# Modulated transformer block with windowed attention, pooling branch and gated output projection

A Trainium2 kernel in Tile, and a series of changes to it. Each change is traced through the code, then its result is given.

The first stage walks eight groups of 512 tokens, normalises and modulates them, and writes the activations, the gates and the pooled branch to DRAM tiles. The attention stage then runs 64 units, one head of one group each: iteration `u` merges `s2_items` of unit `u`, `s1_items` of unit `u + 1`, and projection or output work. Fp32 operands are split into high and low F32R parts for TensorE, while ScalarE and VectorE empty PSUM and, with GpSimd, compute the softmax. Waits come from the reads and writes that the code makes of each tile and from the release of slots that tiles of one tag share. All attention pools must fit together in the 208 KiB per partition that the Trainium skill's page "SBUF — State Buffer" leaves after the DMA scratch.

## The inputs

The reference program's inputs, by name, type and shape:

~~~text
x: float32 [1, 4096, 1024]
c: float32 [1, 1024]
norm_g: float32 [1, 1024]
w_ada: float32 [1, 1024, 3072]
b_ada: float32 [1, 3072]
w_in: float32 [1, 1024, 3072]
q_norm_g: float32 [1, 64]
k_norm_g: float32 [1, 64]
rel_bias: float32 [1, 8, 513]
w_pool: float32 [1, 4, 128, 128]
pool_scale: float32 [1, 512]
w_out: float32 [1, 1024, 1024]
~~~

## The kernel

This version passes the check below.

~~~python
from contextlib import ExitStack
import numpy as np
import concourse.bass as bass
import concourse.tile as tile
from concourse import mybir
from concourse._compat import with_exitstack
from concourse.masks import make_identity
F32 = mybir.dt.float32
F32R = mybir.dt.float32r
BF16 = mybir.dt.bfloat16
I32 = mybir.dt.int32
AF = mybir.ActivationFunctionType
ALU = mybir.AluOpType
AX = mybir.AxisListType
PSUM = bass.MemoryType.PSUM
DRAM = bass.MemoryType.DRAM
P = 128
D = 1024
S = 4096
KT = D // P
SG = 512
NSG = S // SG
NB = SG // P
H = 8
HD = 64
HP = 4
WIN = 640
LOOK = 1
RLB = 2
EPS = 1e-6
NEG = 1e30
C_C, C_NG, C_BA, C_PS, C_GQ, C_GK, C_END = 0, 8, 16, 40, 44, 45, 46
def merge(*lists):
    items = []
    for n, l in enumerate(lists):
        for i, f in enumerate(l):
            items.append(((i + 0.5) / len(l), n, i, f))
    items.sort(key=lambda t: t[:3])
    for t in items:
        t[3]()
@with_exitstack
def block_kernel(ctx, tc, x, xT, par, crow, w_adaT, w_in, w_uT, bias, w_pool, w_out, rcnt, out):
    nc = tc.nc
    ctx.enter_context(nc.allow_non_contiguous_dma(reason="small columns"))
    const = ctx.enter_context(tc.tile_pool(name="const", bufs=1))
    dram = ctx.enter_context(tc.tile_pool(name="dram", bufs=1, space=DRAM))
    w1 = ctx.enter_context(tc.tile_pool(name="w1", bufs=12))
    sh = ctx.enter_context(tc.tile_pool(name="b_h", bufs=3))
    pp = ctx.enter_context(tc.tile_pool(name="pp", bufs=2, space=PSUM))
    hT_d = [dram.tile([NB, P, KT, P], F32, name=f"hT_d{i}") for i in range(NSG)]
    gz_d = [dram.tile([4, P, SG], F32, name=f"gz_d{i}") for i in range(NSG)]
    yT_d = [dram.tile([NB, P, KT, P], F32, name=f"yT_d{i}") for i in range(NSG)]
    rs_d = [dram.tile([1, SG], F32, name=f"rs_d{i}") for i in range(NSG)]
    gate_d = dram.tile([1, D], F32, name="gate_d")
    ident = const.tile([P, P], F32, name="ident")
    make_identity(nc, ident)
    pt = const.tile([P, C_END], F32, name="pt")
    nc.sync.dma_start(pt, par)
    wi = w_in.rearrange("(k p) n -> p k n", p=P)
    xTv = xT.rearrange("(k p) t -> p k t", p=P)
    wo = w_out.rearrange("(k p) n -> p k n", p=P)
    def rsqrt(pool, src, n, inv_n, tag, eng=None):
        v = pool.tile([P, n], F32, name=f"{tag}v", tag=f"{tag}v", bufs=2)
        y = pool.tile([P, n], F32, name=f"{tag}y", tag=f"{tag}y", bufs=2)
        w = pool.tile([P, n], F32, name=f"{tag}w", tag=f"{tag}w", bufs=2)
        nc.vector.tensor_scalar(v, src, inv_n, EPS, op0=ALU.mult, op1=ALU.add)
        nc.vector.tensor_scalar(w.bitcast(I32), v.bitcast(I32), 1, None, op0=ALU.logical_shift_right)
        nc.vector.tensor_scalar(y.bitcast(I32), w.bitcast(I32), -1, 0x5F3759DF, op0=ALU.mult, op1=ALU.add)
        for _ in range(3):
            if eng is not None:
                eng.tensor_tensor(w, y, y, op=ALU.mult)
                eng.tensor_tensor(w, w, v, op=ALU.mult)
                eng.tensor_scalar(w, w, -0.5, 1.5, op0=ALU.mult, op1=ALU.add)
                eng.tensor_tensor(y, w, y, op=ALU.mult)
                continue
            nc.vector.scalar_tensor_tensor(w, y, -0.5, y, op0=ALU.mult, op1=ALU.mult)
            nc.vector.tensor_tensor(w, w, v, op=ALU.mult)
            nc.vector.scalar_tensor_tensor(y, w, 1.5, y, op0=ALU.add, op1=ALU.mult)
        return y
    def split(hi, lo, raw, eng):
        nc.scalar.copy(hi, raw)
        eng.tensor_tensor(lo, raw, hi.bitcast(F32), op=ALU.subtract)
    hq = {}
    NBLK = S // P
    def load_h(src, key, b, half, eng=None):
        sg, i = divmod(b, NB)
        raw = sh.tile([P, 4, P], F32, name="bhr", bufs=2)
        nc.sync.dma_start(raw, src[sg][i, :, half * 4 : half * 4 + 4, :])
        a_ = sh.tile([P, 4, P], F32R, name="bhh")
        l_ = sh.tile([P, 4, P], F32R, name="bhl")
        split(a_, l_, raw, eng or nc.gpsimd)
        for k in range(4):
            hq[key, half * 4 + k] = (a_[:, k, :], l_[:, k, :])
    WB = {}
    def load_wqkv(ph, part, stage, eng):
        q0 = ph * 256
        if part == 0:
            for j in range(KT // 2):
                a_ = w1.tile([P, 2, 512], F32R, name="w")
                b_ = w1.tile([P, 2, 512], F32R, name="w")
                for t in range(2):
                    s_ = stage()
                    r0 = (2 * j + t) * P
                    nc.sync.dma_start(
                        s_.rearrange("p (a n) -> p a n", a=2),
                        w_in[r0 : r0 + P, 0:1024].rearrange("p (a n) -> p a n", a=2)[:, :, q0 : q0 + 256],
                    )
                    split(a_[:, t, :], b_[:, t, :], s_, eng)
                    WB[ph, 0, 2 * j + t] = (a_[:, t, :], b_[:, t, :])
        else:
            for j in range(KT // 4):
                a_ = w1.tile([P, 4, 256], F32R, name="w")
                b_ = w1.tile([P, 4, 256], F32R, name="w")
                for t in range(2):
                    s_ = stage()
                    sv = s_.rearrange("p (a n) -> p a n", a=2)
                    k = 4 * j + 2 * t
                    nc.sync.dma_start(sv, wi[:, k : k + 2, 1024 + q0 : 1280 + q0])
                    split(a_[:, 2 * t : 2 * t + 2, :], b_[:, 2 * t : 2 * t + 2, :], sv, eng)
                    for q in range(2):
                        WB[ph, 1, k + q] = (a_[:, 2 * t + q, :], b_[:, 2 * t + q, :])
    with ExitStack() as ca:
        w2 = ca.enter_context(tc.tile_pool(name="a_w", bufs=12))
        wc = ca.enter_context(tc.tile_pool(name="a_c", bufs=1))
        xp = ca.enter_context(tc.tile_pool(name="a_x", bufs=4))
        hp = ca.enter_context(tc.tile_pool(name="a_h", bufs=9))
        st = ca.enter_context(tc.tile_pool(name="a_st", bufs=2))
        pp2 = ca.enter_context(tc.tile_pool(name="a_pp", bufs=4, space=PSUM))
        ptp = ca.enter_context(tc.tile_pool(name="a_pt", bufs=2, space=PSUM))
        xn, rbs = {}, {}
        def load_x(sg):
            ssq = st.tile([P, NB], F32, name="ssq")
            xs = []
            for b in range(NB):
                xt = xp.tile([P, D], F32, name="xt")
                t0 = sg * SG + b * P
                nc.sync.dma_start(xt, x[t0 : t0 + P, :])
                if sg == 0:
                    junk = xp.tile([P, D], BF16, name="rb", tag="rb", bufs=1)
                else:
                    junk = sh.tile([P, D], BF16, name="bhh", tag="bhh")
                nc.scalar.activation(junk, xt, AF.Square, accum_out=ssq[:, b : b + 1])
                xs.append(xt)
            r = rsqrt(st, ssq, NB, 1.0 / D, "rx")
            if sg == 0:
                for b in range(NB):
                    if b % 2:
                        nc.scalar.activation(xs[b], xs[b], AF.Copy, scale=r[:, b : b + 1])
                    else:
                        nc.vector.tensor_scalar(xs[b], xs[b], r[:, b : b + 1], None, op0=ALU.mult)
                xn[sg] = xs
                return
            nc.sync.dma_start(rs_d[sg].rearrange("o (b p) -> p (o b)", p=P), r)
            rb = xp.tile([P, SG], F32, name="rb", bufs=1)
            nc.sync.dma_start(rb, rs_d[sg].broadcast_to([P, SG]))
            rbs[sg] = rb
        mod = const.tile([P, 24], F32, name="mod")
        gcol = const.tile([P, KT], F32, name="gcol")
        psc = pt[:, C_PS : C_PS + 4]
        cb = wc.tile([P, D], F32, name="cb")
        def ada(pool, n):
            s_ = pool.tile([P, D], F32, name="xt" if pool is xp else "w_s")
            nc.sync.dma_start(s_, w_adaT[n * P : (n + 1) * P, :])
            acc = st.tile([P, 1], F32, name="acc", bufs=4)
            nc.vector.tensor_tensor_reduce(
                out=s_, in0=s_, in1=cb, scale=1.0, scalar=0.0, op0=ALU.mult, op1=ALU.add, accum_out=acc
            )
            nc.vector.tensor_tensor(mod[:, n : n + 1], acc, pt[:, C_BA + n : C_BA + n + 1], op=ALU.add)
        turn = [0]
        def a_stage():
            turn[0] += 1
            t = ("bhh", "bhl")[turn[0] % 2]
            return sh.tile([P, 512], F32, name=t, tag=t)
        G0 = [2560, 1536, 2048]
        WA = {}
        uv = w_uT.rearrange("(g i) k -> i g k", i=P)
        wph = wc.tile([P, 4, P], F32R, name="wph")
        wpl = wc.tile([P, 4, P], F32R, name="wpl")
        def load_wpool():
            s_ = a_stage().rearrange("p (g o) -> p g o", g=4)
            nc.sync.dma_start(s_, w_pool.rearrange("g i o -> i g o"))
            split(wph, wpl, s_, nc.gpsimd)
        WH = {}
        def fold_wu(k):
            j, t = divmod(k, 2)
            if t == 0:
                pool = w1 if j < 2 else w2
                WH[j] = (pool.tile([P, 2, 512], F32R, name="w"), pool.tile([P, 2, 512], F32R, name="w"))
            s_ = a_stage().rearrange("p (g k) -> p g k", g=4)
            nc.sync.dma_start(s_, uv[:, :, k * P : (k + 1) * P])
            a_ = wc.tile([P, 4, P], F32R, name="wuh", bufs=2)
            b_ = wc.tile([P, 4, P], F32R, name="wul", bufs=2)
            split(a_, b_, s_, nc.gpsimd)
            ps = ptp.tile([P, SG], F32, name="xtp")
            for g in range(4):
                o = ps[:, g * P : (g + 1) * P]
                nc.tensor.matmul(o, a_[:, g, :], wph[:, g, :], start=True, stop=False)
                nc.tensor.matmul(o, a_[:, g, :], wpl[:, g, :], start=False, stop=False)
                nc.tensor.matmul(o, b_[:, g, :], wph[:, g, :], start=False, stop=True)
            hi, lo = WH[j][0][:, t, :], WH[j][1][:, t, :]
            split(hi, lo, ps, nc.vector)
            WA[1, k] = (hi, lo)
        def load_wa(g, j):
            pool = w1 if (g == 0 or (g == 1 and j < 2)) else w2
            a_ = pool.tile([P, 2, 512], F32R, name="w")
            b_ = pool.tile([P, 2, 512], F32R, name="w")
            for t in range(2):
                s_ = a_stage()
                nc.sync.dma_start(s_, wi[:, 2 * j + t, G0[g] : G0[g] + 512])
                split(a_[:, t, :], b_[:, t, :], s_, nc.gpsimd if g == 0 else nc.vector)
                WA[g, 2 * j + t] = (a_[:, t, :], b_[:, t, :])
        order = [("zp", g) for g in range(4)] + [("u", g) for g in (3, 2, 1, 0)] + [("za", g) for g in range(4)]
        GI = {"zp": 0, "u": 1, "za": 2}
        hT = {}
        def prep(sg, j):
            xt = xp.tile([P, 2, SG], F32, name="xt")
            nc.sync.dma_start(xt, xTv[:, 2 * j : 2 * j + 2, sg * SG : (sg + 1) * SG])
            for t in range(2):
                k = 2 * j + t
                raw = xt[:, t, :]
                nc.gpsimd.tensor_tensor(raw, raw, rbs[sg], op=ALU.mult)
                nc.vector.tensor_scalar(
                    raw, raw, gcol[:, k : k + 1], mod[:, k : k + 1], op0=ALU.mult, op1=ALU.add
                )
                a_ = hp.tile([P, SG], F32R, name="hhi")
                l_ = hp.tile([P, SG], F32R, name="hlo")
                split(a_, l_, raw, nc.vector)
                nc.sync.dma_start(
                    hT_d[sg][:, :, k, :].rearrange("b p t -> p b t"), raw.rearrange("p (b t) -> p b t", b=NB)
                )
                hT[sg, k] = (a_, l_)
        def trans(sg, k):
            b_ = ptp.tile([P, SG], F32, name="xtp")
            for b in range(NB):
                nc.tensor.transpose(
                    out=b_[:, b * P : (b + 1) * P], in_=xn[sg][b][:, k * P : (k + 1) * P], identity=ident
                )
            raw = sh.tile([P, SG], F32, name="bhr", tag="bhr", bufs=2)
            nc.scalar.activation(
                raw, b_, AF.Identity, scale=gcol[:, k : k + 1], bias=mod[:, k : k + 1]
            )
            a_ = hp.tile([P, SG], F32R, name="hhi")
            l_ = hp.tile([P, SG], F32R, name="hlo")
            split(a_, l_, raw, nc.gpsimd)
            nc.sync.dma_start(
                hT_d[sg][:, :, k, :].rearrange("b p t -> p b t"), raw.rearrange("p (b t) -> p b t", b=NB)
            )
            hT[sg, k] = (a_, l_)
        gzs = {}
        def proj(sg, n, k, ps):
            kind, g = order[n]
            a_, l_ = hT[sg, k]
            wh, wl = WA[GI[kind], k]
            cs = slice(g * P, (g + 1) * P)
            nc.tensor.matmul(ps, wh[:, cs], a_, start=k == 0, stop=False)
            nc.tensor.matmul(ps, wh[:, cs], l_, start=False, stop=False)
            nc.tensor.matmul(ps, wl[:, cs], a_, start=False, stop=k == KT - 1)
        def evac(sg, n, ps):
            kind, g = order[n]
            if kind != "u":
                z_ = wk.tile([P, SG], F32, name="gz", bufs=5)
                nc.scalar.activation(z_, ps, AF.Sigmoid)
                nc.vector.tensor_tensor(z_, z_, ps, op=ALU.mult)
                if kind == "za":
                    nc.sync.dma_start(gz_d[sg][g], z_)
                else:
                    gzs[g] = z_
                return
            u = wk.tile([P, SG + 16], F32, name="u")
            nc.gpsimd.tensor_copy(u[:, 0:16], halo[g])
            nc.scalar.copy(u[:, 16:], ps)
            nc.gpsimd.tensor_copy(halo[g], u[:, SG : SG + 16])
            prev, w = u, 1
            E = SG + 16
            for _ in range(g + 1):
                nx = wk.tile([P, E], F32, name="win")
                lo = 2 * w - 1
                nc.vector.tensor_tensor(nx[:, lo:E], prev[:, lo:E], prev[:, lo - w : E - w], op=ALU.add)
                prev, w = nx, 2 * w
            if sg == 0:
                f = wk.tile([P, 16], F32, name="first")
                nc.vector.tensor_tensor(f, prev[:, 16:32], rc[:, g, :], op=ALU.mult)
            m = prev[:, 16:]
            nc.vector.scalar_tensor_tensor(m, prev[:, 16:], 1.0 / w, u[:, 16:], op0=ALU.mult, op1=ALU.subtract)
            if sg == 0:
                nc.vector.tensor_tensor(m[:, 0:16], f, u[:, 16:32], op=ALU.subtract)
            y = wk.tile([P, SG], F32, name="yp")
            nc.vector.scalar_tensor_tensor(y, m, psc[:, g : g + 1], gzs.pop(g), op0=ALU.mult, op1=ALU.mult)
            store_y(sg, 4 + g, y)
        def store_y(sg, k, y):
            nc.sync.dma_start(
                yT_d[sg][:, :, k, :].rearrange("b p t -> p b t"), y.rearrange("p (b t) -> p b t", b=NB)
            )
        nc.sync.dma_start(cb, crow.broadcast_to([P, D]))
        first = [pp.tile([P, SG], F32, name="ps") for _ in range(2)]
        first += [pp2.tile([P, SG], F32, name="aps") for _ in range(4)]
        with tc.tile_pool(name="a_ada", bufs=4) as ap_:
            ada(ap_, 0)
            ada(ap_, 8)
            with tc.high_priority():
                load_x(0)
            load_wpool()
            for k in range(KT):
                if k % 2 == 0:
                    load_wa(0, k // 2)
                if k > 0:
                    ada(ap_, k)
                    ada(ap_, 8 + k)
                nc.vector.scalar_tensor_tensor(
                    gcol[:, k : k + 1], mod[:, 8 + k : 9 + k], 1.0, pt[:, C_NG + k : C_NG + k + 1],
                    op0=ALU.add, op1=ALU.mult,
                )
                trans(0, k)
                for n in range(4):
                    proj(0, n, k, first[n])
                fold_wu(k)
                for n in range(4, 6):
                    proj(0, n, k, first[n])
        wk = ca.enter_context(tc.tile_pool(name="a_wk", bufs=2))
        rc = wc.tile([P, 4, 16], F32, name="rc")
        nc.sync.dma_start(rc, rcnt)
        halo = [wc.tile([P, 16], F32, name=f"halo{g}") for g in range(4)]
        for g in range(4):
            nc.gpsimd.memset(halo[g], 0.0)
        for sg in range(NSG):
            nxt = sg + 1 < NSG
            for n in range(12):
                if n == 4 and nxt:
                    load_x(sg + 1)
                if sg == 0 and n < 6:
                    ps = first[n]
                    if n >= 2:
                        load_wa(2, n - 2)
                else:
                    ps = pp.tile([P, SG], F32, name="ps") if n % 2 else pp2.tile([P, SG], F32, name="aps")
                    for k in range(KT):
                        proj(sg, n, k, ps)
                        if nxt and n == 11 and k % 2 == 0:
                            prep(sg + 1, k // 2)
                evac(sg, n, ps)
                if not nxt and n == 3:
                    load_wqkv(0, 0, lambda: a_stage(), nc.vector)
                if not nxt and n == 9:
                    for half in range(2):
                        load_h(hT_d, (0, 0), 0, half, nc.vector)
                if not nxt and n == 7:
                    load_wqkv(0, 1, lambda: a_stage(), nc.vector)
            if not nxt:
                for j in range(8):
                    ada(xp, 16 + j)
                nc.sync.dma_start(gate_d.rearrange("o (j p) -> p (o j)", p=P), mod[:, 16:24])
    op = ctx.enter_context(tc.tile_pool(name="b_qk", bufs=6))
    WO = {}
    gate = {}
    def load_wo(n, j, pool, stage):
        a_ = pool.tile([P, 2, 512], F32R, name="w")
        b_ = pool.tile([P, 2, 512], F32R, name="w")
        for t in range(2):
            s_ = stage()
            nc.sync.dma_start(s_, wo[:, 2 * j + t, n * 512 : n * 512 + 512])
            split(a_[:, t, :], b_[:, t, :], s_, nc.gpsimd)
            WO[n, 2 * j + t] = (a_[:, t, :], b_[:, t, :])
    def out_items(key, b, ns, after=None):
        items = []
        hold = {}
        def one(n, k):
            if k == 0:
                hold[n] = pp.tile([P, SG], F32, name="ps")
                if n == ns[0]:
                    xr = hold["x"] = {}
                    for m in ns:
                        xr[m] = op.tile([P, 512], F32, name="qkr")
                        nc.sync.dma_start(xr[m], x[b * P : (b + 1) * P, m * 512 : (m + 1) * 512])
            ps = hold[n]
            a_, l_ = hq[key, k]
            wh, wl = WO[n, k]
            nc.tensor.matmul(ps, a_, wh, start=k == 0, stop=False)
            nc.tensor.matmul(ps, a_, wl, start=False, stop=False)
            nc.tensor.matmul(ps, l_, wh, start=False, stop=k == KT - 1)
            if n == ns[-1] and k in (3, 7) and after is not None:
                load_h(yT_d, *after, k // 4)
            if k == KT - 1:
                ot = op.tile([P, 512], F32, name="qkr")
                nc.vector.tensor_tensor(ot, ps, gate[n], op=ALU.mult)
                xr = hold["x"][n]
                (nc.vector if key[0] != "o" else nc.gpsimd).tensor_tensor(ot, ot, xr, op=ALU.add)
                nc.sync.dma_start(out[b * P : (b + 1) * P, n * 512 : (n + 1) * 512], ot)
        for n in ns:
            for k in range(KT):
                items.append(lambda n=n, k=k: one(n, k))
        return items
    with ExitStack() as cb:
        bp = cb.enter_context(tc.tile_pool(name="b_bias", bufs=1))
        kp = cb.enter_context(tc.tile_pool(name="b_k", bufs=1))
        vp = cb.enter_context(tc.tile_pool(name="b_v", bufs=14))
        qp = cb.enter_context(tc.tile_pool(name="b_q", bufs=2))
        sp = cb.enter_context(tc.tile_pool(name="b_s", bufs=8))
        wk = cb.enter_context(tc.tile_pool(name="b_wk", bufs=2))
        st = cb.enter_context(tc.tile_pool(name="b_st", bufs=4))
        psp = cb.enter_context(tc.tile_pool(name="b_ps", bufs=1, space=PSUM))
        ptp = cb.enter_context(tc.tile_pool(name="b_pt", bufs=3, space=PSUM))
        pop = cb.enter_context(tc.tile_pool(name="b_po", bufs=1, space=PSUM))
        nb = {}
        def load_bias(ph, h):
            t_ = bp.tile([P, WIN], F32, name=f"nb{h}")
            nc.sync.dma_start(t_, bias[ph * HP + h])
            nc.gpsimd.tensor_scalar(t_, t_, -1.0, None, op0=ALU.mult)
            nc.gpsimd.memset(t_[0:64, 576:640], NEG)
            nc.gpsimd.memset(t_[64:128, 0:64], NEG)
            nb[ph, h] = t_
        gqn = bp.tile([P, 1], F32, name="gqn")
        nc.vector.tensor_scalar(gqn, pt[:, C_GQ : C_GQ + 1], -0.125, None, op0=ALU.mult)
        gk = pt[:, C_GK : C_GK + 1]
        ring = [kp.tile([P, 3 * SG], F32R, name=f"kr{h}") for h in range(HP)]
        qlo = [[kp.tile([P, SG], F32R, name=f"ql{h}_{i}") for i in range(2 if h == HP - 1 else 1)] for h in range(HP)]
        for h in range(HP):
            z = slice((1 - h % 2) * HD, (2 - h % 2) * HD)
            for t_ in qlo[h]:
                nc.gpsimd.memset(t_[z].bitcast(F32), 0.0)
        def slot(ph, sg):
            return (ph * NSG + sg) % 3
        Vt, QK, QS, QL = {}, {}, {}, {}
        def proj_items(ph, b, after=None):
            items = []
            hold = {}
            def chunk(c, k):
                if k == 0:
                    hold[c] = pp.tile([P, SG], F32, name="ps")
                ps = hold[c][:, 0:512] if c == 0 else hold[c][:, 0:256]
                a_, l_ = hq[(ph, b), k]
                wh, wl = WB[ph, c, k]
                nc.tensor.matmul(ps, a_, wh, start=k == 0, stop=False)
                nc.tensor.matmul(ps, a_, wl, start=False, stop=False)
                nc.tensor.matmul(ps, l_, wh, start=False, stop=k == KT - 1)
                if k == KT - 1:
                    if c == 0:
                        evac_qk(ps)
                    else:
                        evac_v(ps)
                if c == 1 and k in (3, 7) and after is not None:
                    load_h(*after, k // 4, nc.vector if ph == 0 and b < 5 else None)
            def evac_qk(ps):
                raw = op.tile([P, 512], F32, name="qkr")
                nc.scalar.copy(raw, ps)
                sq = wk.tile([P, 512], F32, name="sq", bufs=1)
                nc.gpsimd.tensor_tensor(sq, raw, raw, op=ALU.mult)
                ssq = st.tile([P, 8], F32, name="ssq")
                nc.vector.tensor_reduce(ssq, sq.rearrange("p (a b) -> p a b", b=HD), axis=AX.X, op=ALU.add)
                r = rsqrt(st, ssq, 8, 1.0 / HD, "rq", nc.gpsimd)
                r3 = raw.rearrange("p (a b) -> p a b", b=HD)
                nc.gpsimd.tensor_tensor(r3, r3, r.unsqueeze(2).broadcast_to([P, 8, HD]), op=ALU.mult)
                QK[ph, b] = raw
            def evac_v(ps):
                v = vp.tile([P, 2, 2, P], F32R, name="v")
                pv = ps.rearrange("p (q e d) -> p q e d", q=2, e=2)
                for e in range(2):
                    hi = v[:, :, e, e * HD : (e + 1) * HD]
                    lo = v[:, :, e, (1 - e) * HD : (2 - e) * HD]
                    split(hi, lo, pv[:, :, e, :], nc.vector)
                Vt[ph, b] = v
            for c in range(2):
                for k in range(KT):
                    items.append(lambda c=c, k=k: chunk(c, k))
            return items
        def tq_items(ph, sg):
            def tq(which, pair):
                ps = ptp.tile([P, SG], F32, name="ptps")
                c0 = which * 256 + pair * P
                for i in range(NB):
                    nc.tensor.transpose(
                        out=ps[:, i * P : (i + 1) * P], in_=QK[ph, sg * NB + i][:, c0 : c0 + P], identity=ident
                    )
                for e in range(2):
                    s0 = slice(e * HD, e * HD + HD)
                    s1 = slice((1 - e) * HD, (1 - e) * HD + HD)
                    if which == 0:
                        qs = qp.tile([P, SG], F32R, name=f"qs{pair}{e}")
                        nc.scalar.activation(qs[s0], ps[s0], AF.Copy, scale=gqn[s0])
                        nc.scalar.activation(qs[s1], ps[s0], AF.Copy, scale=gqn[s0])
                        ql = qlo[2 * pair + e][(ph * NSG + sg) % len(qlo[2 * pair + e])]
                        nc.vector.scalar_tensor_tensor(
                            ql[s0], ps[s0], gqn[s0], qs[s0].bitcast(F32), op0=ALU.mult, op1=ALU.subtract
                        )
                        QL[ph, sg, 2 * pair + e] = ql
                        QS[ph, sg, 2 * pair + e] = qs
                    else:
                        sl = slot(ph, sg) * SG
                        ks = ring[2 * pair + e][:, sl : sl + SG]
                        nc.scalar.activation(ks[s0], ps[s0], AF.Copy, scale=gk[s0])
                        nc.vector.scalar_tensor_tensor(
                            ks[s1], ps[s0], gk[s0], ks[s0].bitcast(F32), op0=ALU.mult, op1=ALU.subtract
                        )
            return [lambda w=w, p=p: tq(w, p) for p in range(2) for w in range(2)]
        Pt, Ot, Ls, rlb = {}, {}, {}, {}
        def s1_items(ph, sg, h):
            def one(i):
                pr, e = divmod(h, 2)
                ps = psp.tile([P, 1024], F32, name="sps")
                qc = slice(i * P, (i + 1) * P)
                sl = slot(ph, sg)
                s0 = i * P
                if sg > 0 and sl > 0:
                    k0 = (sl - 1) * SG + i * P
                    s0 = SG - WIN // 2
                    parts = [(s0, k0, WIN // 2), (SG, k0 + WIN // 2, WIN // 2)]
                else:
                    parts = [(SG, sl * SG, (i + 1) * P)]
                    if sg > 0:
                        parts.insert(0, (i * P, slot(ph, sg - 1) * SG + i * P, SG - i * P))
                ks = ring[h]
                for pos, k0, n in parts:
                    o = ps[:, pos : pos + n]
                    nc.tensor.matmul(o, QS[ph, sg, h][:, qc], ks[:, k0 : k0 + n], start=True, stop=False)
                    nc.tensor.matmul(o, QL[ph, sg, h][:, qc], ks[:, k0 : k0 + n], start=False, stop=True)
                w0 = 0 if sg > 0 else 512 - i * P
                p_ = sp.tile([P, WIN], F32, name="p")
                mx = st.tile([P, 1], F32, name="mx")
                nc.vector.tensor_tensor_reduce(
                    out=p_[:, w0:WIN],
                    in0=ps[:, s0 + w0 : s0 + WIN],
                    in1=nb[ph, h][:, w0:WIN],
                    scale=1.0,
                    scalar=3e38,
                    op0=ALU.add,
                    op1=ALU.min,
                    accum_out=mx,
                )
                if i == 0:
                    Ls[ph, sg, h] = st.tile([P, NB], F32, name="ls")
                ls = Ls[ph, sg, h][:, i : i + 1]
                nc.scalar.activation(p_[:, w0:WIN], p_[:, w0:WIN], AF.Exp, scale=-1.0, bias=mx, accum_out=ls)
                if i == NB - 1:
                    if e == 0:
                        rlb[pr] = wk.tile([P, NB, 2, HD], F32, name="rlx", bufs=1)
                    rl = st.tile([P, NB], F32, name="rl")
                    nc.vector.reciprocal(rl, Ls[ph, sg, h])
                    nc.gpsimd.tensor_copy(rlb[pr][:, :, e, :], rl.unsqueeze(2).broadcast_to([P, NB, HD]))
                Pt[ph, sg, h, i] = p_
            return [lambda i=i: one(i) for i in range(NB)]
        def s2_items(ph, sg, h):
            js = [0, 1, 2, 3] if sg == 0 else [-1, 0, -2, -3, 1, -4, 2, 3]
            pts = {}
            pr, e = divmod(h, 2)
            hold = {}
            def tr(j):
                ilo, ihi = max(j, 0), min(j + 4, 3)
                ps = ptp.tile([P, SG], F32, name="ptps")
                for i in range(ilo, ihi + 1):
                    w = (j - i + 4) * P
                    nc.tensor.transpose(
                        out=ps[:, i * P : (i + 1) * P], in_=Pt[ph, sg, h, i][:, w : w + P], identity=ident
                    )
                r = slice(ilo * P, (ihi + 1) * P)
                a_ = wk.tile([P, SG], F32R, name="pth", bufs=3)
                l_ = wk.tile([P, SG], F32R, name="ptl", bufs=3)
                nc.scalar.copy(a_[:, r], ps[:, r])
                nc.vector.tensor_tensor(l_[:, r], ps[:, r], a_[:, r].bitcast(F32), op=ALU.subtract)
                pts[j] = (a_, l_, r)
            def pv(n):
                j = js[n]
                if n == 0:
                    hold["o"] = pop.tile([P, SG], F32, name="ops")
                o = hold["o"]
                a_, l_, r = pts.pop(j)
                v = Vt[ph, sg * NB + j][:, pr, e, :]
                last = n == len(js) - 1
                nc.tensor.matmul(o[:, r], v, a_[:, r], start=n == 0, stop=False, skip_group_check=True)
                nc.tensor.matmul(o[:, r], v, l_[:, r], start=False, stop=last, skip_group_check=True)
                if last:
                    fin(o)
            def scales():
                gl = hold["g"] = wk.tile([P, SG], F32, name="gzb", bufs=2)
                nc.sync.dma_start(gl, gz_d[sg][ph * 2 + pr])
                ps = ptp.tile([P, SG], F32, name="ptps")
                for i in range(NB):
                    nc.tensor.transpose(
                        out=ps[:, i * P : (i + 1) * P],
                        in_=rlb[pr][:, i].rearrange("p e d -> p (e d)"),
                        identity=ident,
                    )
                nc.vector.tensor_tensor(gl, ps, gl, op=ALU.mult)
            def fin(o):
                if e == 0:
                    Ot[pr] = wk.tile([P, SG], F32, name="osum", bufs=1)
                s0 = slice(e * HD, e * HD + HD)
                s1 = slice((1 - e) * HD, (1 - e) * HD + HD)
                nc.scalar.copy(Ot[pr][s0], o[s1])
                nc.vector.tensor_tensor(Ot[pr][s0], o[s0], Ot[pr][s0], op=ALU.add)
                if e == 1:
                    nc.gpsimd.tensor_tensor(Ot[pr], Ot[pr], hold["g"], op=ALU.mult)
                    store_y(sg, ph * 2 + pr, Ot[pr])
            n = len(js)
            seq = [lambda m=m: tr(js[m]) for m in range(LOOK)]
            for m in range(n):
                if m + LOOK < n:
                    seq.append(lambda m=m: tr(js[m + LOOK]))
                seq.append(lambda m=m: pv(m))
                if e == 1 and m == n // 2 - 1:
                    seq.append(scales)
            return seq
        units = [(ph, sg, h) for ph in range(2) for sg in range(NSG) for h in range(HP)]
        stage = lambda: sh.tile([P, 512], F32, name="bhr", tag="bhr", bufs=2)
        seq = [(ph, b) for ph in range(2) for b in range(NBLK)]
        NOUT = 12
        outs = [("o", b) for b in range(NOUT)]
        chain = [(hT_d, kb, kb[1]) for kb in seq] + [(yT_d, ko, ko[1]) for ko in outs]
        after = {chain[i][1]: chain[i + 1] for i in range(len(chain) - 1)}
        after[outs[-1]] = (yT_d, ("r", NOUT), NOUT)
        plan = {u: [] for u in range(-1, 64)}
        for b in range(6):
            plan[-1].append((0, b))
        for u in range(26):
            plan[u].append((0, u + 6))
        for u, bs in ((27, (0,)), (28, (1, 2)), (29, (3,)), (30, (4,)), (31, (5,))):
            plan[u] += [(1, b) for b in bs]
        for u in range(32, 58):
            plan[u].append((1, u - 26))
        for n, ko in enumerate(outs):
            plan[58 + n // 2].append(ko)
        for h in range(HP):
            load_bias(0, h)
        def block_items(kb):
            if kb[0] == "o":
                return out_items(kb, kb[1], [0], after[kb][1:] if kb in after else None)
            nx = after.get(kb)
            if nx is not None and nx[1][0] == "o":
                nx = None
            if nx is not None:
                nx = (nx[0], nx[1], nx[2])
            it = proj_items(*kb, after=nx)
            if kb[1] >= 4 and kb[1] % 4 == 0:
                for n, f in enumerate(tq_items(kb[0], kb[1] // 4 - 1)):
                    it.insert((2 if kb != (0, 4) else 9) + (5 if kb != (0, 4) else 3) * n, f)
            return it
        for u in range(-1, 64):
            if u >= 28 and u < 32:
                load_bias(1, u - 28)
            work = [f for kb in plan[u] for f in block_items(kb)]
            none = lambda: None
            if u in (26, 58):
                work = [none] * 6 + [f for t in tq_items(u // 58, NSG - 1) for f in (t, none, none)] + work
            if u == 27:
                work = [none] * 20 + work
            if u == 58:
                load_h(yT_d, outs[0], 0, 0)
                load_h(yT_d, outs[0], 0, 1)
            if u < 0:
                for f in work:
                    f()
                merge(s1_items(*units[0]))
                continue
            s1 = s1_items(*units[u + 1]) if u + 1 < 64 else []
            merge(s2_items(*units[u]), s1, work)
            if u == 25:
                load_wqkv(1, 0, stage, nc.gpsimd)
                load_wqkv(1, 1, stage, nc.vector)
            if u == 57:
                for n in range(2):
                    gate[n] = ring[n][:, SG : 2 * SG].bitcast(F32)
                    nc.sync.dma_start(gate[n], gate_d[:, n * 512 : (n + 1) * 512].broadcast_to([P, 512]))
                for j in range(KT // 2):
                    load_wo(0, j, w1, stage)
                for j in range(2):
                    load_wo(1, j, w1, stage)
    with ExitStack() as cd:
        w3 = cd.enter_context(tc.tile_pool(name="d_w", bufs=4))
        gp = cd.enter_context(tc.tile_pool(name="d_g", bufs=1))
        stage = lambda: sh.tile([P, 512], F32, name="bhr", tag="bhr", bufs=2)
        for n in range(2):
            gate[n] = gp.tile([P, 512], F32, name=f"gate{n}")
            nc.sync.dma_start(gate[n], gate_d[:, n * 512 : (n + 1) * 512].broadcast_to([P, 512]))
        rest = [("r", b, [0]) for b in range(NOUT, NOUT + 4)]
        rest += [("r", b, [0, 1]) for b in range(NOUT + 4, NBLK)] + [("s", b, [1]) for b in range(NOUT + 4)]
        for i, (t, b, ns) in enumerate(rest):
            nx = None
            if i + 1 < len(rest):
                t2, b2, _ = rest[i + 1]
                nx = ((t2, b2), b2)
            for f in out_items((t, b), b, ns, nx):
                f()
            if i in (1, 2):
                load_wo(1, i + 1, w3, stage)
def kernel(**inputs):
    import concourse.bacc as _bacc
    from concourse.bass_utils import run_bass_kernel_spmd as _run
    a = {k: np.asarray(v) for k, v in inputs.items()}
    col = lambda v: np.ascontiguousarray(v.reshape(-1, P).T)
    par = np.concatenate(
        [
            col(a["c"][0]),
            col(a["norm_g"][0]),
            col(a["b_ada"][0]),
            col(a["pool_scale"][0]),
            np.tile(a["q_norm_g"][0], 2).reshape(P, 1),
            np.tile(a["k_norm_g"][0], 2).reshape(P, 1),
        ],
        axis=1,
    )
    rel = np.arange(WIN)[None, :] - 512 - np.arange(P)[:, None]
    idx = np.clip(rel, -256, 256) + 256
    bias = a["rel_bias"][0][:, idx]
    cnt = np.minimum(np.arange(1, 17)[None, :], np.array([2, 4, 8, 16])[:, None]).astype(np.float32)
    rcnt = np.broadcast_to((np.float32(1.0) / cnt)[None], (P, 4, 16))
    arrays = {
        "x": a["x"][0],
        "xT": a["x"][0].T,
        "par": par,
        "crow": a["c"],
        "w_adaT": a["w_ada"][0].T,
        "w_in": a["w_in"][0],
        "w_uT": a["w_in"][0][:, 1536:2048].T,
        "bias": bias,
        "w_pool": a["w_pool"][0],
        "w_out": a["w_out"][0],
        "rcnt": rcnt,
    }
    arrays = {f"in_{k}_dram": np.ascontiguousarray(v) for k, v in arrays.items()}
    nc = _bacc.Bacc("TRN2", target_bir_lowering=False, num_devices=1)
    args = [
        nc.dram_tensor(k, v.shape, mybir.dt.from_np(v.dtype), kind="ExternalInput").ap() for k, v in arrays.items()
    ]
    args.append(nc.dram_tensor("out_0_dram", (S, D), F32, kind="ExternalOutput").ap())
    with tile.TileContext(nc, schedule_with_timeline_sim=True) as tc:
        block_kernel(tc, *args)
    r = _run(nc, [arrays], core_ids=[0])
    return r.results[0]["out_0_dram"].reshape(1, S, D)
~~~

## The check

Each version is built for the chip and then run in the instruction-level simulator with its race detector on. The run must end, and the outputs must be finite and agree with the reference within bounds. A version can fail by a data race (a PSUM bank conflict among them), a semaphore race, a deadlock, NaN or inf, wrong values, a read of memory that it has not written, or a refusal by the build. The simulator fills memory that was never written with NaN and refuses most reads of bytes that still belong to an earlier tile. Tile gives a tile its slot at its first write; tiles of one tag take their slots in the order in which the code first writes them, while other ready work may be reordered; a deadlock over slots is found when the kernel is built.

## Change 1, to the kernel above

~~~diff
--- before.py
+++ after.py
@@ -349,7 +349,7 @@
                 for j in range(8):
                     ada(xp, 16 + j)
                 nc.sync.dma_start(gate_d.rearrange("o (j p) -> p (o j)", p=P), mod[:, 16:24])
-    op = ctx.enter_context(tc.tile_pool(name="b_qk", bufs=6))
+    op = ctx.enter_context(tc.tile_pool(name="b_qk", bufs=8))
     WO = {}
     gate = {}
     def load_wo(n, j, pool, stage):
@@ -411,14 +411,13 @@
         gqn = bp.tile([P, 1], F32, name="gqn")
         nc.vector.tensor_scalar(gqn, pt[:, C_GQ : C_GQ + 1], -0.125, None, op0=ALU.mult)
         gk = pt[:, C_GK : C_GK + 1]
-        ring = [kp.tile([P, 3 * SG], F32R, name=f"kr{h}") for h in range(HP)]
-        qlo = [[kp.tile([P, SG], F32R, name=f"ql{h}_{i}") for i in range(2 if h == HP - 1 else 1)] for h in range(HP)]
+        ring = [kp.tile([P, 2 * SG], F32R, name=f"kr{h}") for h in range(HP)]
+        qlo = [kp.tile([P, SG], F32R, name=f"ql{h}") for h in range(HP)]
         for h in range(HP):
             z = slice((1 - h % 2) * HD, (2 - h % 2) * HD)
-            for t_ in qlo[h]:
-                nc.gpsimd.memset(t_[z].bitcast(F32), 0.0)
+            nc.gpsimd.memset(qlo[h][z].bitcast(F32), 0.0)
         def slot(ph, sg):
-            return (ph * NSG + sg) % 3
+            return (ph * NSG + sg) % 2
         Vt, QK, QS, QL = {}, {}, {}, {}
         def proj_items(ph, b, after=None):
             items = []
@@ -476,8 +475,8 @@
                     if which == 0:
                         qs = qp.tile([P, SG], F32R, name=f"qs{pair}{e}")
                         nc.scalar.activation(qs[s0], ps[s0], AF.Copy, scale=gqn[s0])
-                        nc.scalar.activation(qs[s1], ps[s0], AF.Copy, scale=gqn[s0])
-                        ql = qlo[2 * pair + e][(ph * NSG + sg) % len(qlo[2 * pair + e])]
+                        nc.sync.dma_start(qs[s1].bitcast(F32), qs[s0].bitcast(F32))
+                        ql = qlo[2 * pair + e]
                         nc.vector.scalar_tensor_tensor(
                             ql[s0], ps[s0], gqn[s0], qs[s0].bitcast(F32), op0=ALU.mult, op1=ALU.subtract
                         )
@@ -490,7 +489,7 @@
                         nc.vector.scalar_tensor_tensor(
                             ks[s1], ps[s0], gk[s0], ks[s0].bitcast(F32), op0=ALU.mult, op1=ALU.subtract
                         )
-            return [lambda w=w, p=p: tq(w, p) for p in range(2) for w in range(2)]
+            return {(w, p): (lambda w=w, p=p: tq(w, p)) for p in range(2) for w in range(2)}
         Pt, Ot, Ls, rlb = {}, {}, {}, {}
         def s1_items(ph, sg, h):
             def one(i):
@@ -628,19 +627,26 @@
             if nx is not None:
                 nx = (nx[0], nx[1], nx[2])
             it = proj_items(*kb, after=nx)
-            if kb[1] >= 4 and kb[1] % 4 == 0:
-                for n, f in enumerate(tq_items(kb[0], kb[1] // 4 - 1)):
-                    it.insert((2 if kb != (0, 4) else 9) + (5 if kb != (0, 4) else 3) * n, f)
+            if kb == (0, 4):
+                t = tq_items(0, 0)
+                for n, wp in enumerate(((0, 0), (1, 0), (0, 1), (1, 1))):
+                    it.insert(9 + 3 * n, t[wp])
             return it
+        turns = {u: [] for u in range(-1, 64)}
+        for g in range(1, 2 * NSG):
+            t = tq_items(g // NSG, g % NSG)
+            turns[4 * g - 2] += [t[0, 0], t[1, 0]]
+            turns[4 * g - 1] += [t[0, 1]]
+            turns[4 * g] += [t[1, 1]]
         for u in range(-1, 64):
             if u >= 28 and u < 32:
                 load_bias(1, u - 28)
             work = [f for kb in plan[u] for f in block_items(kb)]
             none = lambda: None
-            if u in (26, 58):
-                work = [none] * 6 + [f for t in tq_items(u // 58, NSG - 1) for f in (t, none, none)] + work
-            if u == 27:
-                work = [none] * 20 + work
+            if u in (26, 27):
+                work = [none] * (16 if u == 26 else 20) + work
+            for n, f in enumerate(turns[u]):
+                work.insert(min(len(work), 3 + 6 * n), f)
             if u == 58:
                 load_h(yT_d, outs[0], 0, 0)
                 load_h(yT_d, outs[0], 0, 1)
@@ -656,7 +662,7 @@
                 load_wqkv(1, 1, stage, nc.vector)
             if u == 57:
                 for n in range(2):
-                    gate[n] = ring[n][:, SG : 2 * SG].bitcast(F32)
+                    gate[n] = bp.tile([P, 512], F32, name=f"gate{n}")
                     nc.sync.dma_start(gate[n], gate_d[:, n * 512 : (n + 1) * 512].broadcast_to([P, 512]))
                 for j in range(KT // 2):
                     load_wo(0, j, w1, stage)
~~~

The change cuts `ring` to two slots and `qlo` to one tile per head, copies `qs[s1]` by DMA, spreads the `tq` calls over units through `turns`, gives `gate` its own tiles and sets `b_qk` to eight. Two things are to be checked: whether each `tq` write into `ring` and `qlo` follows the previous group's last `s1_items` read, and whether `QK` tiles stay held in `qkr` until their last transpose.

Iteration `u` emits `s1_items(*units[u + 1])`, so head h of group g scores in iteration 4g+h−1. With `% 2`, group g writes the ring slot that group g−1 reads as its previous keys. `turns` places pair 0 in 4g−2, and heads 0 and 1 of group g−1 read last in 4g−5 and 4g−4. For pair 1 the queries come in 4g−1 and the keys in 4g, while heads 2 and 3 read last in 4g−3 and 4g−2. Every write of `ring` and `qlo` stands behind the old readers and ahead of its own, 4g−1 to 4g+2. The DMA into `qs[s1]` follows the activation on `qs[s0]`, and the matmul on `QS` waits for both.

Blocks 4g to 4g+3 stay in `qkr` until `t[1, 1]` in iteration 4g, inserted at index 3, ahead of that iteration's `evac_qk` at `k == KT - 1`. Blocks up to 4g+5 exist by then, six tiles in eight slots. In 58 and 59 four are held, which leaves four for `xr` and `ot`. The pools sum to 182 KiB plus 22 for `b_wk`, under 208.

Verdict: it passes the check.

Result: the version passed the check.

## Change 2, to the kernel above

~~~diff
--- before.py
+++ after.py
@@ -51,6 +51,7 @@
     gz_d = [dram.tile([4, P, SG], F32, name=f"gz_d{i}") for i in range(NSG)]
     yT_d = [dram.tile([NB, P, KT, P], F32, name=f"yT_d{i}") for i in range(NSG)]
     rs_d = [dram.tile([1, SG], F32, name=f"rs_d{i}") for i in range(NSG)]
+    rl_d = [dram.tile([1, SG], F32, name=f"rl_d{i}") for i in range(4)]
     gate_d = dram.tile([1, D], F32, name="gate_d")
     ident = const.tile([P, P], F32, name="ident")
     make_identity(nc, ident)
@@ -412,11 +413,6 @@
         nc.vector.tensor_scalar(gqn, pt[:, C_GQ : C_GQ + 1], -0.125, None, op0=ALU.mult)
         gk = pt[:, C_GK : C_GK + 1]
         ring = [kp.tile([P, 3 * SG], F32R, name=f"kr{h}") for h in range(HP)]
-        qlo = [[kp.tile([P, SG], F32R, name=f"ql{h}_{i}") for i in range(2 if h == HP - 1 else 1)] for h in range(HP)]
-        for h in range(HP):
-            z = slice((1 - h % 2) * HD, (2 - h % 2) * HD)
-            for t_ in qlo[h]:
-                nc.gpsimd.memset(t_[z].bitcast(F32), 0.0)
         def slot(ph, sg):
             return (ph * NSG + sg) % 3
         Vt, QK, QS, QL = {}, {}, {}, {}
@@ -470,6 +466,9 @@
                     nc.tensor.transpose(
                         out=ps[:, i * P : (i + 1) * P], in_=QK[ph, sg * NB + i][:, c0 : c0 + P], identity=ident
                     )
+                if which == 0:
+                    ql = qp.tile([P, SG], F32R, name=f"ql{pair}")
+                    QL[ph, sg, pair] = ql
                 for e in range(2):
                     s0 = slice(e * HD, e * HD + HD)
                     s1 = slice((1 - e) * HD, (1 - e) * HD + HD)
@@ -477,11 +476,9 @@
                         qs = qp.tile([P, SG], F32R, name=f"qs{pair}{e}")
                         nc.scalar.activation(qs[s0], ps[s0], AF.Copy, scale=gqn[s0])
                         nc.scalar.activation(qs[s1], ps[s0], AF.Copy, scale=gqn[s0])
-                        ql = qlo[2 * pair + e][(ph * NSG + sg) % len(qlo[2 * pair + e])]
                         nc.vector.scalar_tensor_tensor(
                             ql[s0], ps[s0], gqn[s0], qs[s0].bitcast(F32), op0=ALU.mult, op1=ALU.subtract
                         )
-                        QL[ph, sg, 2 * pair + e] = ql
                         QS[ph, sg, 2 * pair + e] = qs
                     else:
                         sl = slot(ph, sg) * SG
@@ -495,6 +492,7 @@
         def s1_items(ph, sg, h):
             def one(i):
                 pr, e = divmod(h, 2)
+                rows = slice(e * HD, e * HD + HD)
                 ps = psp.tile([P, 1024], F32, name="sps")
                 qc = slice(i * P, (i + 1) * P)
                 sl = slot(ph, sg)
@@ -511,7 +509,7 @@
                 for pos, k0, n in parts:
                     o = ps[:, pos : pos + n]
                     nc.tensor.matmul(o, QS[ph, sg, h][:, qc], ks[:, k0 : k0 + n], start=True, stop=False)
-                    nc.tensor.matmul(o, QL[ph, sg, h][:, qc], ks[:, k0 : k0 + n], start=False, stop=True)
+                    nc.tensor.matmul(o, QL[ph, sg, pr][rows, qc], ks[rows, k0 : k0 + n], start=False, stop=True)
                 w0 = 0 if sg > 0 else 512 - i * P
                 p_ = sp.tile([P, WIN], F32, name="p")
                 mx = st.tile([P, 1], F32, name="mx")
@@ -530,11 +528,18 @@
                 ls = Ls[ph, sg, h][:, i : i + 1]
                 nc.scalar.activation(p_[:, w0:WIN], p_[:, w0:WIN], AF.Exp, scale=-1.0, bias=mx, accum_out=ls)
                 if i == NB - 1:
-                    if e == 0:
-                        rlb[pr] = wk.tile([P, NB, 2, HD], F32, name="rlx", bufs=1)
                     rl = st.tile([P, NB], F32, name="rl")
                     nc.vector.reciprocal(rl, Ls[ph, sg, h])
-                    nc.gpsimd.tensor_copy(rlb[pr][:, :, e, :], rl.unsqueeze(2).broadcast_to([P, NB, HD]))
+                    rd = rl_d[h]
+                    nc.sync.dma_start(rd.rearrange("o (b p) -> p (o b)", p=P), rl)
+                    if e == 0:
+                        rlb[pr] = wk.tile([P, SG], F32, name="rlb", bufs=RLB)
+                    nc.sync.dma_start(rlb[pr][rows], rd.broadcast_to([HD, SG]))
+                    if e == 1:
+                        g_ = rlb[pr]
+                        gl = wk.tile([P, SG], F32, name="gzb", bufs=1)
+                        nc.sync.dma_start(gl, gz_d[sg][ph * 2 + pr])
+                        nc.gpsimd.tensor_tensor(g_, g_, gl, op=ALU.mult)
                 Pt[ph, sg, h, i] = p_
             return [lambda i=i: one(i) for i in range(NB)]
         def s2_items(ph, sg, h):
@@ -568,26 +573,17 @@
                 nc.tensor.matmul(o[:, r], v, l_[:, r], start=False, stop=last, skip_group_check=True)
                 if last:
                     fin(o)
-            def scales():
-                gl = hold["g"] = wk.tile([P, SG], F32, name="gzb", bufs=2)
-                nc.sync.dma_start(gl, gz_d[sg][ph * 2 + pr])
-                ps = ptp.tile([P, SG], F32, name="ptps")
-                for i in range(NB):
-                    nc.tensor.transpose(
-                        out=ps[:, i * P : (i + 1) * P],
-                        in_=rlb[pr][:, i].rearrange("p e d -> p (e d)"),
-                        identity=ident,
-                    )
-                nc.vector.tensor_tensor(gl, ps, gl, op=ALU.mult)
             def fin(o):
                 if e == 0:
                     Ot[pr] = wk.tile([P, SG], F32, name="osum", bufs=1)
                 s0 = slice(e * HD, e * HD + HD)
                 s1 = slice((1 - e) * HD, (1 - e) * HD + HD)
-                nc.scalar.copy(Ot[pr][s0], o[s1])
-                nc.vector.tensor_tensor(Ot[pr][s0], o[s0], Ot[pr][s0], op=ALU.add)
+                t_ = wk.tile([P, SG], F32, name="oshift", bufs=1)
+                nc.scalar.copy(t_[s0], o[s1])
+                nc.vector.tensor_tensor(Ot[pr][s0], o[s0], t_[s0], op=ALU.add)
                 if e == 1:
-                    nc.gpsimd.tensor_tensor(Ot[pr], Ot[pr], hold["g"], op=ALU.mult)
+                    g_ = rlb[pr]
+                    nc.gpsimd.tensor_tensor(Ot[pr], Ot[pr], g_, op=ALU.mult)
                     store_y(sg, ph * 2 + pr, Ot[pr])
             n = len(js)
             seq = [lambda m=m: tr(js[m]) for m in range(LOOK)]
@@ -595,8 +591,6 @@
                 if m + LOOK < n:
                     seq.append(lambda m=m: tr(js[m + LOOK]))
                 seq.append(lambda m=m: pv(m))
-                if e == 1 and m == n // 2 - 1:
-                    seq.append(scales)
             return seq
         units = [(ph, sg, h) for ph in range(2) for sg in range(NSG) for h in range(HP)]
         stage = lambda: sh.tile([P, 512], F32, name="bhr", tag="bhr", bufs=2)
~~~

The change packs both heads' low query parts into one rotating `ql` tile per pair and carries the softmax reciprocals through `rl_d` into `rlb`, replacing the transposes in `scales`. Two things are to be checked: whether `QL[rows]` against `ks[rows]` gives exactly the low-by-high product for each head, and whether each `rlb` tile holds its own pair's gated scales until `fin` reads it.

In `tq(0, pair)` both values of `e` write one `ql` through `ql[s0]`: the even head fills partitions 0–63, the odd head 64–127. `rows` in `s1_items` is the same half, and there `ks` holds the high part of that head's keys, with the low part in the other half. The second matmul therefore contracts 64 partitions of low query with high key and adds them to the sum that `QS` opened. With two slots, group g's `ql`, written in iteration 4g−2, takes the place of group g−2's, last read in 4g−6.

`rlb[pr]` is created in iteration 4g+2pr−1, completed and multiplied by `gl` in 4g+2pr, and read by `fin` in 4g+2pr+1. The same key is rebound, and the slot reused under `RLB = 2`, only in 4g+2pr+3. `rl_d[h]` is written and read through one tracked DRAM tile, and position b·128+p holds `rl[p, b]`, so each broadcast row carries the reciprocals in token order. The pools take 182 KiB plus 24 for `b_wk`, inside 208.

Verdict: it passes the check.

Result: the version passed the check.

## Change 3, to the kernel above

~~~diff
--- before.py
+++ after.py
@@ -349,7 +349,7 @@
                 for j in range(8):
                     ada(xp, 16 + j)
                 nc.sync.dma_start(gate_d.rearrange("o (j p) -> p (o j)", p=P), mod[:, 16:24])
-    op = ctx.enter_context(tc.tile_pool(name="b_qk", bufs=6))
+    op = ctx.enter_context(tc.tile_pool(name="b_qk", bufs=8))
     WO = {}
     gate = {}
     def load_wo(n, j, pool, stage):
~~~

The change raises the `b_qk` pool, which holds the `qkr` tiles, from six slots to eight and leaves everything else as it was. Two things are to be checked: whether the pools open together with `b_qk` in the attention stage fit in a partition of SBUF, and whether the projection and output items that share `qkr` stay correct with eight slots.

Per partition `w1` holds twelve 4 KiB tiles, 48 KiB, and `b_h` holds 2+3+3 tiles of 2 KiB, 16. `b_bias` takes four rows of 640 floats, 10. `b_k` takes 24 for `ring` and 10 for five `qlo` tiles, `b_v` 28, `b_q` four tags of two slots, 16, and `b_s` 20. A `qkr` tile is [P, 512] in F32, 2 KiB, so `bufs=8` makes `b_qk` 16.

These add up to 188 KiB. `b_wk` comes next with `sq`, `rlx` and `osum` at 2 each, `gzb` at 4, `pth` and `ptl` at 6 each: 22 KiB. The total of 210 exceeds the 208 KiB of a partition, even before `ident` and `pt` in `const` are counted. `b_wk` finds less than 20 KiB free, and the layout fails there.

The use of `qkr` is not at fault. The order of first writes is unchanged, and two more slots only take waits away from `evac_qk` and `out_items`. The kernel cannot be placed in memory, so nothing is left to run.

Verdict: the build refuses it.

Result: the version was refused by the build.

~~~text
ValueError: Not enough space for pool "b_wk" with 22 kb per partition, max_allocated=0 in MemoryType.SB. There was 19 kb per partition left
  Pool allocated at kernel.py:398
  line 724, in kernel: block_kernel(tc, *args)
~~~

## Change 4, on top of change 1

~~~diff
--- before.py
+++ after.py
@@ -393,7 +393,7 @@
         bp = cb.enter_context(tc.tile_pool(name="b_bias", bufs=1))
         kp = cb.enter_context(tc.tile_pool(name="b_k", bufs=1))
         vp = cb.enter_context(tc.tile_pool(name="b_v", bufs=14))
-        qp = cb.enter_context(tc.tile_pool(name="b_q", bufs=2))
+        qp = cb.enter_context(tc.tile_pool(name="b_q", bufs=1))
         sp = cb.enter_context(tc.tile_pool(name="b_s", bufs=8))
         wk = cb.enter_context(tc.tile_pool(name="b_wk", bufs=2))
         st = cb.enter_context(tc.tile_pool(name="b_st", bufs=4))
~~~

The change gives the `b_q` pool one slot per tag instead of two, so each `qs` tile takes the place of the previous group's. Two things are to be checked: whether every `tq` write of a `qs` tag comes after the last `s1_items` read of that tag's earlier tile, and whether the DMA into `qs[s1]` is ordered with the slot's readers and its next writer.

Head h of group g scores in iteration 4g+h−1, because iteration `u` emits `s1_items(*units[u + 1])`. `turns` puts `t[0, 0]`, the first write of `qs00` and `qs01`, in 4g−2. Group g−1's tiles of these tags are last read in 4g−5 and 4g−4. `t[0, 1]` writes `qs10` and `qs11` in 4g−1, and their old readers stand in 4g−3 and 4g−2. Each slot wait points to matmuls earlier in the code, and those need nothing from the new tile, so no circle forms.

`nc.sync.dma_start(qs[s1].bitcast(F32), qs[s0].bitcast(F32))` reads what the activation wrote and fills the half that the `QS` matmuls also read. They wait for its completion semaphore, and the Trainium skill's page "DMA: Bandwidth & Descriptors" states that the full 16 means that all data has landed.

A tile is released after all its accessors: activation, DMA, `scalar_tensor_tensor` and every matmul. The next group's activation writes the slot only then, so neither half is overwritten early. `b_q` shrinks by 8 KiB, so the pools still fit.

Verdict: it passes the check.

Result: the version passed the check.

## Change 5, to the kernel above

~~~diff
--- before.py
+++ after.py
@@ -412,7 +412,7 @@
         nc.vector.tensor_scalar(gqn, pt[:, C_GQ : C_GQ + 1], -0.125, None, op0=ALU.mult)
         gk = pt[:, C_GK : C_GK + 1]
         ring = [kp.tile([P, 3 * SG], F32R, name=f"kr{h}") for h in range(HP)]
-        qlo = [[kp.tile([P, SG], F32R, name=f"ql{h}_{i}") for i in range(2 if h == HP - 1 else 1)] for h in range(HP)]
+        qlo = [[kp.tile([P, SG], F32R, name=f"ql{h}_{i}") for i in range(2)] for h in range(HP)]
         for h in range(HP):
             z = slice((1 - h % 2) * HD, (2 - h % 2) * HD)
             for t_ in qlo[h]:
@@ -477,7 +477,7 @@
                         qs = qp.tile([P, SG], F32R, name=f"qs{pair}{e}")
                         nc.scalar.activation(qs[s0], ps[s0], AF.Copy, scale=gqn[s0])
                         nc.scalar.activation(qs[s1], ps[s0], AF.Copy, scale=gqn[s0])
-                        ql = qlo[2 * pair + e][(ph * NSG + sg) % len(qlo[2 * pair + e])]
+                        ql = qlo[2 * pair + e][(ph * NSG + sg) % 2]
                         nc.vector.scalar_tensor_tensor(
                             ql[s0], ps[s0], gqn[s0], qs[s0].bitcast(F32), op0=ALU.mult, op1=ALU.subtract
                         )
~~~

The change gives every head two `qlo` tiles, where only the last head had two, and selects between them by the parity of the group. Two things are to be checked: whether the attention-stage pools fit in a partition of SBUF with the three added tiles, and whether both tiles of each head have their unused half zeroed before the matmul on `QL` reads it.

Each `qlo` tile is [P, SG] in F32R, 2 KiB per partition. `range(2)` for all four heads makes eight of them, 16 KiB, where five took 10. With 24 KiB for `ring`, `b_k` becomes 40. The pools opened around it take 48 for `w1`, 16 for `b_h`, 12 for `b_qk`, 10 for `b_bias`, 28 for `b_v`, 16 for `b_q` and 20 for `b_s`. The sum up to `b_s` is 190 KiB.

`b_wk` is next and needs 22: `sq`, `rlx` and `osum` 2 each, `gzb` 4, `pth` and `ptl` 6 each. That makes 212 KiB against the 208 of a partition, with `const` still uncounted. Under 18 KiB is left for `b_wk`, and its placement fails.

The zeroing holds. `for t_ in qlo[h]` visits both tiles and clears the half `z`, which is the half other than `s0` for that head, before any `tq` runs. `tq` writes only `ql[s0]`, so the zeros stay for every group. The layout alone stops the kernel.

Verdict: the build refuses it.

Result: the version was refused by the build.

~~~text
ValueError: Not enough space for pool "b_wk" with 22 kb per partition, max_allocated=0 in MemoryType.SB. There was 17 kb per partition left
  Pool allocated at kernel.py:398
  line 724, in kernel: block_kernel(tc, *args)
~~~

## Change 6, on top of change 1

~~~diff
--- before.py
+++ after.py
@@ -349,7 +349,7 @@
                 for j in range(8):
                     ada(xp, 16 + j)
                 nc.sync.dma_start(gate_d.rearrange("o (j p) -> p (o j)", p=P), mod[:, 16:24])
-    op = ctx.enter_context(tc.tile_pool(name="b_qk", bufs=8))
+    op = ctx.enter_context(tc.tile_pool(name="b_qk", bufs=6))
     WO = {}
     gate = {}
     def load_wo(n, j, pool, stage):
~~~

The change lowers the `b_qk` pool, which holds the `qkr` tiles, from eight slots to six. Two things are to be checked: whether six `qkr` slots serve the output items of units 58 to 60 while the last group's `QK` tiles are still held, and whether in unit 4g the last transpose of a group precedes the `evac_qk` that needs its slot.

Group 15 has its last transposes, `t[1, 1]`, in iteration 60. Its four `QK` tiles are held through 58 and 59, while group 14's went free in 56, so two `qkr` slots remain. An output block with `ns` of `[0]` asks for `xr` at `k == 0` and `ot` at `k == KT - 1`. The add frees `xr` and the store frees `ot`; their inputs are `ps`, `gate` and `x`, none of which needs a pending transpose. The next block's two tiles take those freed slots, since a slot of the tag comes from the free pool, so the outputs advance in pairs.

In iteration 4g the blocks 4g to 4g+5 are held: group g−1 released its tiles in 4g−4, and block 4g+5 was evacuated in 4g−1. That is six tiles in six slots. `turns[4 * g]` has one entry, inserted at index 3, while `evac_qk` of block 4g+6 then runs at item 8. The transposes need only written tiles, a `ptps` slot and ring readers that ended by 4g−2, so they free four slots first. At the phase change, iteration 28 finds five held and 32 finds six.

Verdict: it passes the check.

Result: the version passed the check.

## Change 7, to the kernel above

~~~diff
--- before.py
+++ after.py
@@ -581,11 +581,10 @@
                 nc.vector.tensor_tensor(gl, ps, gl, op=ALU.mult)
             def fin(o):
                 if e == 0:
-                    Ot[pr] = wk.tile([P, SG], F32, name="osum", bufs=1)
+                    Ot[pr] = wk.tile([P, SG], F32, name="osum", bufs=2)
                 s0 = slice(e * HD, e * HD + HD)
                 s1 = slice((1 - e) * HD, (1 - e) * HD + HD)
-                nc.scalar.copy(Ot[pr][s0], o[s1])
-                nc.vector.tensor_tensor(Ot[pr][s0], o[s0], Ot[pr][s0], op=ALU.add)
+                nc.vector.tensor_tensor(Ot[pr][s0], o[s0], o[s1], op=ALU.add)
                 if e == 1:
                     nc.gpsimd.tensor_tensor(Ot[pr], Ot[pr], hold["g"], op=ALU.mult)
                     store_y(sg, ph * 2 + pr, Ot[pr])
~~~

The change drops the scalar copy in `fin`, adds `o[s0]` and `o[s1]` in one vector instruction and gives `osum` two slots. Two things are to be checked: whether that `tensor_tensor` may take both inputs from the PSUM tile `o`, and whether the attention-stage pools fit in a partition of SBUF with the second `osum` slot.

`hold["o"]` comes from `pop`, a pool opened with `space=PSUM`, and `fin` slices it into `o[s0]` and `o[s1]`. The line `nc.vector.tensor_tensor(Ot[pr][s0], o[s0], o[s1], op=ALU.add)` thus has two tensor inputs in PSUM. The Trainium skill's page "PSUM — Partial Sum Buffer" allows a VectorE instruction one such input and says that trn2 reads the second as zeros without an error. `o[s1]` carries the product with the low part of V, so a chip would lose it silently. The build refuses the instruction where `fin` issues it, at the last `pv` of iteration 0.

The memory is a second fault. `w1` 48, `b_h` 16, `b_qk` 12, `b_bias` 10, `b_k` 34, `b_v` 28, `b_q` 16 and `b_s` 20 make 184 KiB. `b_wk` with two `osum` slots needs 24, which makes 208 before `ident` and the rest of `const` are added, so it does not fit. The instruction is met first: the first `fin` is traced while tags of `b_wk` are still to come, such as `gzb` in iteration 1.

Verdict: the build refuses it.

Result: the version was refused by the build.

~~~text
AssertionError: tensor_tensor: in0 and in1 cannot both be in PSUM; an instruction reads at most one non-scalar input from PSUM (copy one to SBUF first)
  line 40, in merge: t[3]()
  line 596, in <lambda>: seq.append(lambda m=m: pv(m))
  line 570, in pv: fin(o)
  line 587, in fin: nc.vector.tensor_tensor(Ot[pr][s0], o[s0], o[s1], op=ALU.add)
~~~

## Change 8, on top of change 4

~~~diff
--- before.py
+++ after.py
@@ -580,11 +580,10 @@
                 nc.vector.tensor_tensor(gl, ps, gl, op=ALU.mult)
             def fin(o):
                 if e == 0:
-                    Ot[pr] = wk.tile([P, SG], F32, name="osum", bufs=1)
+                    Ot[pr] = wk.tile([P, SG], F32, name="osum", bufs=2)
                 s0 = slice(e * HD, e * HD + HD)
                 s1 = slice((1 - e) * HD, (1 - e) * HD + HD)
-                nc.scalar.copy(Ot[pr][s0], o[s1])
-                nc.vector.tensor_tensor(Ot[pr][s0], o[s0], Ot[pr][s0], op=ALU.add)
+                nc.vector.tensor_tensor(Ot[pr][s0], o[s0], o[s1], op=ALU.add)
                 if e == 1:
                     nc.gpsimd.tensor_tensor(Ot[pr], Ot[pr], hold["g"], op=ALU.mult)
                     store_y(sg, ph * 2 + pr, Ot[pr])
~~~

The change drops the scalar copy in `fin`, adds `o[s0]` and `o[s1]` in one vector instruction and gives `osum` two slots. Two things are to be checked: whether that `tensor_tensor` may take both inputs from the PSUM tile `o`, and whether each `osum` tile keeps its first head's half until the second head's `fin` has multiplied and stored it.

`o` is `hold["o"]`, a tile of `pop`, and that pool is opened with `space=PSUM`. The new line `nc.vector.tensor_tensor(Ot[pr][s0], o[s0], o[s1], op=ALU.add)` names it twice, so both tensor inputs of one VectorE instruction lie in PSUM. Only one may: trn2 reads a second PSUM input as zeros and reports nothing. `o[s0]` is the product with the high part of V and `o[s1]` that with the low part, so the sum would lack its second term on a chip too. The build rejects the instruction when `fin` first issues it. That is in iteration 0, at the `pv` with `n == len(js) - 1`.

The `osum` tiles are in order. The even head creates `Ot[pr]` in iteration 4g+2pr and fills its half. The odd head adds its half, multiplies and calls `store_y` in 4g+2pr+1, and the next pair's tile comes in 4g+2pr+2 with a slot of its own. Memory suffices too: 174 KiB of other pools and 24 for `b_wk`. The two PSUM inputs alone stop the build.

Verdict: the build refuses it.

Result: the version was refused by the build.

~~~text
AssertionError: tensor_tensor: in0 and in1 cannot both be in PSUM; an instruction reads at most one non-scalar input from PSUM (copy one to SBUF first)
  line 40, in merge: t[3]()
  line 595, in <lambda>: seq.append(lambda m=m: pv(m))
  line 569, in pv: fin(o)
  line 586, in fin: nc.vector.tensor_tensor(Ot[pr][s0], o[s0], o[s1], op=ALU.add)
~~~
